# A change to a kernel

A Trainium2 kernel in raw Bass. Each change is traced through the code before it is run; then its result is given, and at the end why.

## The inputs

From the reference program:

~~~python
D_MODEL = 1024
BATCH = 1
SEQ = 256
DEPTH = 1
N_META = 16
CHUNK = 128
PAD_FRONT = CHUNK - N_META
D_MIX = D_MODEL
RET_HEADS = 4
RET_DK = D_MIX // 2 // RET_HEADS
RET_DV = D_MIX // 2 // RET_HEADS
MLSTM_HEADS = 4
MLSTM_DH = D_MIX // 2 // MLSTM_HEADS
CONV_K = 5
N_EXPERTS = 16
EC_CAPACITY = 2
D_FF = 128 * ((8 * D_MODEL // 3 + 127) // 128)
ROPE_BASE = 10000.0
EPS = 1e-6
NEG = -1e30
RET_QK = RET_HEADS * RET_DK
RET_V = RET_HEADS * RET_DV
ML_W = MLSTM_HEADS * MLSTM_DH
N_GATES = 4 * MLSTM_HEADS
PROJ_SIZES = (RET_QK, RET_QK, RET_V, RET_V, ML_W, ML_W, ML_W, ML_W, N_GATES)
PROJ_COLS = sum(PROJ_SIZES)
SPLIT_AT = tuple(int(s) for s in np.cumsum(PROJ_SIZES)[:-1])
CTX_LEN = 256
GRID_W = 64
H_A = 4
DK_A = 128
DV_A = 128
C_A = H_A * DV_A
SHORT_CONV = 5
CHUNK_2 = 64
H_B = 8
N_B = 64
C_B = H_B * N_B
LORA_W = 64
LORA_A = 64
LORA_G = 128
A_COLS = 4 * C_A + 4 * H_A
B_COLS = 3 * C_B + 2 * LORA_W + 2 * LORA_A + LORA_G
IN_COLS = A_COLS + B_COLS + 2 * D_MODEL
def setup_inputs(seed=0):
    out = dict(first_inputs(seed))
    for name, value in second_inputs(seed + 1).items():
        if name != "x":
            out[name + "_2"] = value
    return out
def setup_inputs(seed=0):
    import zlib
    import numpy as np
    out = dict(_drawn_inputs(seed))
    spreads = {}
    factors = {'conv_b': 4.911,
     'ada_b_2': 4.355,
     'norm_mix_g_2': 3.356,
     'norm_ffn_g_2': 2.678,
     'gdn_a_log_2': 3.359,
     'gdn_onorm_g_2': 6.382,
     'rwkv_w2_2': 5.988,
     'rwkv_a0_2': 5.411,
     'rwkv_k_k_2': 16.72,
     'rwkv_k_a_2': 3.621,
     'rwkv_lnx_g_2': 27.5,
     'rwkv_lnx_b_2': 180.083,
     'router_grp_b_2': 196.084,
     'router_exp_b_2': 22.429,
     'c_ctx_2': 2.819}
    for name, (base, spread) in spreads.items():
        noise = np.random.default_rng([zlib.crc32(name.encode()), seed]).standard_normal(out[name].shape)
        drawn = base * np.exp(spread * noise) if base else spread * noise
        out[name] = jnp.asarray(drawn.astype(out[name].dtype))
    for name, factor in factors.items():
        out[name] = (out[name] * factor).astype(out[name].dtype)
    return out
~~~

## The kernel

This version passes the check below. Parts that the changes do not touch are left out, as marked.

~~~python
from contextlib import ExitStack, contextmanager
import concourse.bass as bass
from concourse import mybir
import numpy as np
F32 = mybir.dt.float32
ALU = mybir.AluOpType
ACT = mybir.ActivationFunctionType
AX_X = mybir.AxisListType.X
P = 128
BANK = 512
D = 1024
KT = D // P
SEQ, N_META = 256, 16
TOKS = N_META + SEQ
# ... lines 15 to 18 left out
N_EXP, CAP = 16, 2 * TOKS // 16
SLOT = 64
PAIRS = N_EXP // 2
FF = 2816
FT = FF // P
RING, PIECE = 6, FF
# ... lines 25 to 31 left out
def param_columns():
    at, col = {}, 0
    for batch in PARAMS:
        for name, rows in batch:
            at[name] = col
            col += rows
    return at, col
CONSTS = [("ident", P), ("ones", P), ("half_ones", P), ("tri_le", P), ("tri_ge", P), ("tri_lt", P), ("tri_gt", P),
          ("iota", SLOT)]
CONSTS_A = [("rot", P), ("cos", TOKS), ("sin", TOKS), ("cosq", TOKS), ("sinq", TOKS), ("pos", TOKS), ("posj", 3)]
# ... lines 42 to 48 stand in the diff
    c = {
        "ident": np.eye(P), "ones": np.ones((P, P)), "half_ones": (row // 64 == colm // 64) * 1.0,
        "tri_le": (row <= colm) * 1.0, "tri_ge": (row >= colm) * 1.0,
# ... lines 52 to 54 left out
    half = P // 2
# ... lines 56 to 63 left out
    c["join"] = np.concatenate([*lower, *(m.T for m in lower)], 1) * 1.0
    twice = lambda m: np.concatenate([m[0:C7, 0:C7]] * 2, 0) * 1.0
    c["join7"] = np.concatenate([*(twice(m) for m in lower[:6]), *(twice(m.T) for m in lower[:6])], 1)
# ... lines 67 to 73 stand in the diff
    given, taken = {}, {}
    DBG = debug
    with ExitStack() as ctx:
        def sem(name):
            s = ctx.enter_context(nc.semaphore(name))
            given[name] = 0
            return s
# ... lines 81 to 86 left out
        def up(s, n=1):
            given[s.name] += n
            return n
        def due(eng, s, n=1):
            key = (str(eng.engine), s.name)
            taken[key] = taken.get(key, 0) + n
            return passed(eng, s) + taken[key]
        def own(eng, s):
            return passed(eng, s) + given[s.name]
# ... lines 96 to 110 left out
        def sb(name, cols):
            return ctx.enter_context(nc.sbuf_tensor(name, [P, cols], F32))
        ps = [ctx.enter_context(nc.psum_tensor(f"bank{i}", [P, BANK], F32)) for i in range(8)]
        ring = sb("ring", RING * PIECE)
        landed = [sem(f"slot{i}_landed") for i in range(RING)]
# ... lines 116 to 118 left out
        dve_order, act_order, pool_order = sem("dve_order"), sem("act_order"), sem("pool_order")
# ... lines 120 to 135 left out
        def column_pieces(w, c0, cols, halves=2):
            kts = KT // halves
            return [piece(w[h * kts * P:(h + 1) * kts * P, c0:c0 + cols].rearrange("(k p) c -> p k c", p=P),
                          kts * cols, "p (k c) -> p k c", {"k": kts}) for h in range(halves)]
        def rows_pieces(w, rows_at_once=2):
            n = w.shape[0] // P
            return [piece(w[i * P:min(i + rows_at_once, n) * P, :].rearrange("(k p) c -> p k c", p=P),
                          min(rows_at_once, n - i) * D, "p (k c) -> p k c", {"k": min(rows_at_once, n - i)})
                    for i in range(0, n, rows_at_once)]
        GC = sum(n for _, n in CONSTS)
        cst_all = sb("consts", GC)
        C = {}
        at = 0
        for name, n in CONSTS:
            C[name] = cst_all[:, at:at + n]
# ... lines 151 to 159 stand in the diff
            v = arena[:, top[0]:top[0] + cols]
            top[0] += cols
            assert top[0] <= arena.shape[1], top[0]
            return v.rearrange(shape, **names) if shape else v
        def pc(name, i):
            return prm[:, PCOL[name] + i:PCOL[name] + i + 1]
        mm = nc.tensor.matmul
        ACTV = nc.scalar.activation
        TT, TS, STT = nc.vector.tensor_tensor, nc.vector.tensor_scalar, nc.vector.scalar_tensor_tensor
        ident = C["ident"]
        h1 = ar(3 * D, "p (t d) -> p t d", t=3)
        mixer_floor = top[0]
        cst_a = ar(sum(n for _, n in CONSTS_A))
        at = 0
        for name, n in CONSTS_A:
            C[name] = cst_a[:, at:at + n]
# ... lines 176 to 221 left out
        def norm_act(act, src, tiles, buf=xn):
# ... lines 223 to 225 left out
            for t, (r, _) in enumerate(tiles):
                ACTV(ss[:r, t:t + 1], ss[:r, t:t + 1], ACT.Sqrt, scale=1.0 / D, bias=eps_col[:r, :]).then_inc(norm_std_ready, up(norm_std_ready))
                act.wait_ge(norm_std_ready, own(act, norm_std_ready))
        def norm_dve(dve, src, tiles, dst=xn):
            for t, (r, _) in enumerate(tiles):
# ... lines 231 to 234 left out
                signal = xn_ready if t == len(tiles) - 1 else dve_order
                ins.then_inc(signal, up(signal))
                dve.wait_ge(signal, own(dve, signal))
# ... lines 238 to 272 left out
        JOBS = [("mlstm", h) for h in range(H1)] + [("ret", h) for h in range(H1)]
# ... lines 274 to 278 left out
        def rows_product(pe, views, xT, tiles, base=0):
            n = sum(w.shape[1] for w, _, _, _ in views)
            at = 0
# ... lines 282 to 317 left out
        x_cur_ready, gate_done, hid_done, hid_turned, hidT_ready, y_read = (
# ... lines 319 to 343 left out
        def final_norm_dve(dve, src, dst):
            norm_dve(dve, src, TILES2, u2)
            for t in range(2):
                signal = final_ready if t else dve_order
# ... lines 348 to 351 left out
        x1 = h1[:, 1:3, :]
# ... lines 353 to 511 left out
        sgate_ready, merge_read, m_row_filled, m_row_read = (
            sem(n) for n in ("sgate_ready", "merge_read", "m_row_filled", "m_row_read"))
        top[0] = rwkv_floor
        N_GRP, PER_GRP = 4, 8
        N_EXP2, DE = N_GRP * PER_GRP, 256
        xn2 = ar(2 * D, "p (t d) -> p t d", t=2)
        m5_row = ar(D)
        g_out = ar(D)
        CAP2 = 64
        N_MORE = (2 * SEQ - N_EXP2) // CAP2
        N_TILES = N_EXP2 + N_MORE
        N_PAIRS2 = (N_TILES + 1) // 2
        GROUP = BANK // CAP2
# ... lines 525 to 534 stand in the diff
            C[name] = cst_d[:, at:at + n]
            at += n
        LG = N_GRP + N_EXP2
# ... lines 538 to 545 left out
        quad = ar(4 * 2, "p (n t) -> p n t", n=4)
        wt1, wt2 = quad[:, 2, :], quad[:, 3, :]
        mk1, mk2, mask, place, over = (ar(2 * N_EXP2, "p (t e) -> p t e", t=2) for _ in range(5))
        more, before, upto, delta = (ar(N_EXP2) for _ in range(4))
        owner, owner2 = (ar(N_MORE * N_EXP2, "p (j e) -> p j e", j=N_MORE) for _ in range(2))
        owner_f = ar(N_MORE)
        gsh = ar(2 * 2 * N_GROUPS2, "p (n t g) -> p n t g", n=2, t=2)
# ... lines 553 to 561 stand in the diff
        def moe_piece(e, which):
            w = (A["moe_w_gate_2"], A["moe_w_up_2"], A["moe_w_down_2"])[which].rearrange("g e k f -> (g e) k f")
            return w[bass.ds(e, 1), :, :].rearrange("o (k p) c -> p (o k) c", p=P)
        moe_order = []
        for i in range(N_PAIRS2):
# ... lines 567 to 572 stand in the diff
            n = moe_at[tau, which]
            k = n % len(moe_slots)
            pe.wait_ge(tile_landed[k], tile_count0[k] + 16 * (n // len(moe_slots) + 1))
# ... lines 576 to 580 left out
        summed_ready, out_ready = sem("summed_ready"), sem("out_ready")
        block = ctx.enter_context(nc.Block())
        @block.sync
        def _(sp):
# ... lines 585 to 602 left out
            def issue(lo, hi):
                for n in range(lo, hi):
                    src, view, k, _ = pieces[n]
                    if n >= RING:
                        sp.wait_ge(piece_used, n - RING + 1)
# ... lines 608 to 617 left out
            with looped(sp, LOOPS, PER) as i:
                for b in range(2):
                    for j in range(EXPERT_PIECES):
# ... lines 621 to 625 left out
                        sp.wait_ge(piece_used, i * PER["piece_used"] + n - RING + 1)
# ... lines 627 to 648 left out
            for dst, src in ((router_w[:, :, 0:N_GRP], A["router_grp_2"].rearrange("(k p) e -> p k e", p=P)),
# ... lines 650 to 654 left out
                sp.dma_start(dst, src).then_inc(moe_landed, up(moe_landed, 16))
            owner_of = {}
            for n, (tau, which) in enumerate(moe_order):
# ... lines 658 to 660 left out
                elif which == 0:
                    if tau == N_EXP2:
                        sp.wait_ge(owners_ready, due(sp, owners_ready))
# ... lines 664 to 676 left out
        def _(pool):
# ... lines 678 to 681 left out
            for i in range(8):
                kind = "q" if i < 4 else ""
                dst = (rqT if i < 4 else rkT)[:, i % 4, :]
                nc.gpsimd.tensor_tensor(dst, rot_in[:, i, :], C["cos" + kind], ALU.mult).then_inc(cos_done, up(cos_done))
# ... lines 686 to 688 left out
            for n, (kind, h) in enumerate(JOBS):
                for d in range(2 if kind == "mlstm" else 0):
                    for j, (r, off) in enumerate(TILES):
                        w = weights2[2 * (n % 2) + d][:r, j, off:off + r]
                        pool.wait_ge(masks_asked, due(pool, masks_asked))
                        nc.gpsimd.tensor_tensor(w, w, C["tri_le" if d == 0 else "tri_ge"][:r, :r], ALU.mult).then_inc(masks_done, up(masks_done))
# ... lines 695 to 703 left out
            nc.gpsimd.memset(xsT[:, N_EXP:N_EXP + 2], 0.0).then_inc(pool_order, up(pool_order))
# ... lines 705 to 710 left out
            with looped(pool, LOOPS, PER) as i:
                for b in range(2):
                    pool.wait_ge(piece_used, after_piece(i, b, 2 * KT - 1))
                    nc.gpsimd.tensor_copy(x_cur[b].unsqueeze(1), xsT[:, bass.ds(2 * i + b + 2, 1)]).then_inc(x_cur_ready, up(x_cur_ready))
# ... lines 715 to 728 left out
            for n in range(NC7):
                for d in range(2):
                    pool.wait_ge(ll_copied, due(pool, ll_copied))
                    for s0, s1 in ((0, 1), (1, 5)):
                        full = [P, s1 - s0, 4, C7]
                        nc.gpsimd.tensor_tensor(steps7[d][:, s0:s1], ll[d][:, 1].unsqueeze(1).to_broadcast(full),
                                                join7[:, 1 - d, s0 + 1:s1 + 1].unsqueeze(2).to_broadcast(full), ALU.mult).then_inc(steps7_ready, up(steps7_ready))
                        pool.wait_ge(steps7_ready, own(pool, steps7_ready))
            pool.drain().then_inc(phase_ended, 1)
            pool.wait_ge(phase_ended, phase_end(pool))
            pool.drain().then_inc(phase_ended, 1)
# ... lines 740 to 745 stand in the diff
            act.wait_ge(pad_ready, due(act, pad_ready))
            norm_act(act, h1, TILES)
            ACTV(tmp8, lgam, ACT.Abs).then_inc(act_order, up(act_order))
# ... lines 749 to 796 left out
            for n, (kind, h) in enumerate(JOBS):
                for d in range(2 if kind == "mlstm" else 1):
                    for j, (r, off) in enumerate(TILES):
# ... lines 800 to 802 left out
                        ACTV(w, w, ACT.Exp, scale=-1.0 if kind == "mlstm" else 1.0).then_inc(exps_ready, up(exps_ready))
# ... lines 804 to 829 left out
            act.drain().then_inc(y_read, up(y_read))
            with looped(act, LOOPS, PER) as i:
                for b in range(2):
                    for c, at, n in HID_BANKS:
# ... lines 834 to 837 left out
                        ACTV(hid[0:CAP, at:at + n], ps[c][0:CAP, 0:n], ACT.Silu).then_inc(silu_done, up(silu_done))
# ... lines 839 to 842 left out
                    last.then_inc(y_read, up(y_read))
# ... lines 844 to 959 left out
            def products7_act(n):
                for d in range(2):
                    act.wait_ge(prod7, due(act, prod7))
                    ACTV(ll[d].rearrange("p m q c -> p (m q c)"), ps[4 * d][:, :], ACT.Copy).then_inc(ll_copied, up(ll_copied))
# ... lines 964 to 972 left out
            for n in range(NC7):
                level7_act(0)
                for d in range(2):
                    act.wait_ge(turned7, due(act, turned7))
                    ACTV(bkT[d].rearrange("p m q c -> p (m q c)"), ps[4 * d + 3][:, :], ACT.Copy).then_inc(bkT_copied, up(bkT_copied))
                level7_act(1)
                for d in range(2):
                    act.wait_ge(u0_filled, due(act, u0_filled))
                    ACTV(u0[d], first7(4 * d + 2), ACT.Copy).then_inc(u0_copied, up(u0_copied))
                for i in (2, 3, 4):
                    level7_act(i)
                for d in range(2):
                    act.wait_ge(u7_filled, due(act, u7_filled))
                    ACTV(u7[d], first7(4 * d + 2), ACT.Copy, scale=-1.0).then_inc(u7_copied, up(u7_copied))
# ... lines 987 to 1005 left out
            act.wait_ge(m_row_filled, due(act, m_row_filled))
            for b in range(2):
                last = ACTV(mod_row[:, b * BANK:(b + 1) * BANK], ps[4 + b][:, :], ACT.Copy)
# ... lines 1009 to 1012 left out
            norm_act(act, x1, TILES2, xn2)
            act.wait_ge(m_row_filled, due(act, m_row_filled))
            for b in range(2):
                last = ACTV(m5_row[:, b * BANK:(b + 1) * BANK], ps[2 + b][:, :], ACT.Copy)
# ... lines 1017 to 1019 left out
            ACTV(gp, gp, ACT.Exp).then_inc(exp_ready, up(exp_ready))
            act.wait_ge(exp_ready, own(act, exp_ready))
# ... lines 1022 to 1038 stand in the diff
            nc.vector.memset(eps_col, EPS).then_inc(dve_order, up(dve_order))
            dve.wait_ge(dve_order, own(dve, dve_order))
            nc.vector.memset(small[:, 47:48], 1e-5 * 64).then_inc(dve_order, up(dve_order))
# ... lines 1042 to 1051 left out
            nc.vector.tensor_copy(prm[:, :], ps[7][:, 0:n_params]).then_inc(products_read, up(products_read))
            dve.wait_ge(products_read, own(dve, products_read))
            dve.wait_ge(softplus_out, due(dve, softplus_out))
            STT(lgam, lgam, 0.0, tmp8, ALU.min, ALU.subtract).then_inc(dve_order, up(dve_order))
            dve.wait_ge(dve_order, own(dve, dve_order))
            for k in range(KT):
                dve.wait_ge(xnT_ready, due(dve, xnT_ready))
                TS(uT[:, k, :], ps[k][:, 0:TOKS], pc("mix_norm_g", k), None, ALU.mult).then_inc(dve_order, up(dve_order))
# ... lines 1060 to 1062 left out
            for c in range(8):
                if c % 4 == 0:
                    dve.wait_ge(proj_read, due(dve, proj_read, 5 if c == 0 else 1))
                TS(qkm[:, c, :], conv_in[:, c, 0:TOKS], pc("conv_w", c), pc("conv_b", c), ALU.mult, ALU.add).then_inc(dve_order, up(dve_order))
                dve.wait_ge(dve_order, own(dve, dve_order))
                for j in range(1, 5):
                    signal = conv_in_ready if j == 4 else dve_order
                    STT(qkm[:, c, :], conv_in[:, c, j:j + TOKS], pc("conv_w", 8 * j + c), qkm[:, c, :], ALU.mult, ALU.add).then_inc(signal, up(signal))
                    dve.wait_ge(signal, own(dve, signal))
            dve.wait_ge(proj_ready, due(dve, proj_ready))
            for d in range(2):
                TS(lf_row, ps[2 + d][0:4, 0:TOKS], bias4[:, 2 + d:3 + d], None, ALU.add).then_inc(softplus_in, up(softplus_in))
                dve.wait_ge(softplus_in, own(dve, softplus_in))
                dve.wait_ge(softplus_out, due(dve, softplus_out))
                STT(lf_row, lf_row, 0.0, em_row(d), ALU.min, ALU.subtract).then_inc(dve_order, up(dve_order))
# ... lines 1078 to 1080 left out
                STT(g_row(d), ps[d][0:4, 0:TOKS], bias4[:, d:d + 1], b_row, ALU.add, ALU.subtract).then_inc(dve_order, up(dve_order))
# ... lines 1082 to 1088 left out
            for i in range(8):
                kind = "q" if i < 4 else ""
# ... lines 1091 to 1093 left out
                TT(part, ps[i][:, 0:TOKS], C["sin" + kind], ALU.mult).then_inc(dve_order, up(dve_order))
# ... lines 1095 to 1104 left out
            TS(tmp8, lgam, -1.0, None, ALU.mult).then_inc(dve_order, up(dve_order))
            dve.wait_ge(dve_order, own(dve, dve_order))
            def weigh(n):
                kind, h = JOBS[n]
# ... lines 1109 to 1111 left out
                for d in ways:
                    for j, (r, off) in enumerate(TILES):
                        c0, c1 = reach(j, d) if kind == "mlstm" else (0, TOKS)
                        w = weights2[2 * (n % 2) + d][:r, j, c0:c1]
                        if kind == "mlstm":
                            TS(w, ps[3 + d][:r, c0:c1], gate_cols[:r, j, 4 * d + h:4 * d + h + 1], 0.0, ALU.subtract, ALU.max).then_inc(exps_asked, up(exps_asked))
                            dve.wait_ge(exps_asked, own(dve, exps_asked))
                        else:
                            back = weights2[2 * (n % 2) + 1][:r, j, :]
                            TS(w, C["pos"][:r, :], C["posj"][:r, j:j + 1], 0.0, ALU.subtract, ALU.max).then_inc(dve_order, up(dve_order))
                            dve.wait_ge(dve_order, own(dve, dve_order))
                            TS(back, C["pos"][:r, :], C["posj"][:r, j:j + 1], 0.0, ALU.subtract, ALU.min).then_inc(dve_order, up(dve_order))
                            dve.wait_ge(dve_order, own(dve, dve_order))
                            TS(w, w, lgam[:r, h:h + 1], None, ALU.mult).then_inc(dve_order, up(dve_order))
                            dve.wait_ge(dve_order, own(dve, dve_order))
                            STT(w, back, tmp8[:r, 4 + h:5 + h], w, ALU.mult, ALU.add).then_inc(exps_asked, up(exps_asked))
# ... lines 1128 to 1130 left out
                for d in ways:
                    for j, (r, off) in enumerate(TILES):
# ... lines 1133 to 1135 left out
                        if kind == "mlstm":
                            STT(w[:, c0:c1], ps[j][:r, c0:c1], float(P) ** -0.5, w[:, c0:c1], ALU.mult, ALU.mult).then_inc(masks_asked, up(masks_asked))
# ... lines 1138 to 1144 left out
            def gather_heads(n):
                kind, h = JOBS[n]
# ... lines 1147 to 1209 left out
            for t, (r, _) in enumerate(TILES):
                for half in range(2):
                    cols = slice(half * BANK, (half + 1) * BANK)
                    signal = x_ready if (t, half) == (2, 1) else dve_order
# ... lines 1214 to 1306 left out
            for t, (r, _) in enumerate(TILES):
                for half in range(2):
                    cols = slice(half * BANK, (half + 1) * BANK)
                    signal = x_ready if (t, half) == (2, 1) else dve_order
# ... lines 1311 to 1338 left out
            for b in gdn_in:
# ... lines 1340 to 1342 left out
                signal = pad_ready2 if b is gdn_in[1] else dve_order
# ... lines 1344 to 1490 left out
            for b in shift_in:
                nc.vector.memset(b[:, :, :, 0:1], 0.0).then_inc(dve_order, up(dve_order))
                dve.wait_ge(dve_order, own(dve, dve_order))
                signal = pads7 if b is shift_in[1] else dve_order
# ... lines 1495 to 1645 left out
            for c in range(NCL):
# ... lines 1647 to 1661 left out
                for h in range(2):
                    rows = slice(C7 * h, C7 * (h + 1))
                    ins = TT(blocks(yx7, h), y[rows], var7[rows].unsqueeze(2).to_broadcast([C7, 4, C7]), ALU.mult)
                    signal = y7_ready if h else dve_order
# ... lines 1666 to 1700 left out
            for t in range(2):
                for half in range(2):
                    cols = slice(half * BANK, (half + 1) * BANK)
# ... lines 1704 to 1706 left out
                    TT(x1[:, t, cols], x1[:, t, cols], v, ALU.add).then_inc(dve_order, up(dve_order))
# ... lines 1708 to 1710 left out
            STT(gains2, mods[:, 4 * KT:5 * KT, 0], 1.0, prm[:, PCOL["norm_ffn_g_2"]:PCOL["norm_ffn_g_2"] + KT], ALU.add, ALU.mult).then_inc(dve_order, up(dve_order))
            dve.wait_ge(dve_order, own(dve, dve_order))
            norm_dve(dve, x1, TILES2, xn2)
            for k in range(KT):
                dve.wait_ge(xnT_ready, due(dve, xnT_ready))
                TS(tT[:, k, :], ps[k][:, 0:SEQ], gains2[:, k:k + 1], mods[:, 3 * KT + k, 0:1], ALU.mult, ALU.add).then_inc(tT_ready, up(tT_ready))
                dve.wait_ge(tT_ready, own(dve, tT_ready))
            dve.wait_ge(moe_landed, due(dve, moe_landed, 96))
            dve.wait_ge(logits_ready, due(dve, logits_ready))
            wide_t = lambda v, n: v.unsqueeze(2).to_broadcast([P, 2, n])
            def first_of(dst, cnt, v, best, n):
                TT(dst, v, wide_t(best, n), ALU.is_equal).then_inc(dve_order, up(dve_order))
# ... lines 1723 to 1727 left out
                TS(cnt, cnt, 1.0, None, ALU.is_equal).then_inc(dve_order, up(dve_order))
# ... lines 1729 to 1731 left out
            TT(logits, ps[0][:, 0:2 * LG].rearrange("p (t e) -> p t e", t=2), router_b.unsqueeze(1).to_broadcast([P, 2, LG]), ALU.add).then_inc(dve_order, up(dve_order))
            dve.wait_ge(dve_order, own(dve, dve_order))
            lgrp = logits[:, :, 0:N_GRP]
            nc.vector.tensor_reduce(gmax, lgrp, AX_X, ALU.max).then_inc(dve_order, up(dve_order))
# ... lines 1736 to 1739 left out
            nc.vector.tensor_reduce(psel, gp, AX_X, ALU.add).then_inc(dve_order, up(dve_order))
# ... lines 1741 to 1745 left out
            nc.vector.tensor_reduce(psel, gp, AX_X, ALU.max).then_inc(dve_order, up(dve_order))
            dve.wait_ge(dve_order, own(dve, dve_order))
            first_of(gsel, gcnt, gp, psel, N_GRP)
            TT(comb, logits[:, :, N_GRP:LG].rearrange("p t (g e) -> p t g e", g=N_GRP),
                 gsel.unsqueeze(3).to_broadcast([P, 2, N_GRP, PER_GRP]), ALU.mult).then_inc(dve_order, up(dve_order))
# ... lines 1751 to 1755 left out
            nc.vector.tensor_reduce(max1, ing, AX_X, ALU.max).then_inc(dve_order, up(dve_order))
            dve.wait_ge(dve_order, own(dve, dve_order))
            first_of(sel1, ecnt, ing, max1, PER_GRP)
            STT(rest, sel1, -3.0e38, ing, ALU.mult, ALU.add).then_inc(dve_order, up(dve_order))
            dve.wait_ge(dve_order, own(dve, dve_order))
            nc.vector.tensor_reduce(max2, rest, AX_X, ALU.max).then_inc(dve_order, up(dve_order))
            dve.wait_ge(dve_order, own(dve, dve_order))
            first_of(sel2, ecnt, rest, max2, PER_GRP)
            TT(wt2, max2, max1, ALU.subtract).then_inc(exp_asked, up(exp_asked))
# ... lines 1765 to 1771 left out
            TT(mask, mk1, mk2, ALU.add).then_inc(mask_ready, up(mask_ready))
            dve.wait_ge(mask_ready, own(dve, mask_ready))
            dve.wait_ge(exp_ready, due(dve, exp_ready))
            TS(wt1, wt2, 1.0, None, ALU.add).then_inc(dve_order, up(dve_order))
            dve.wait_ge(dve_order, own(dve, dve_order))
            nc.vector.reciprocal(wt1, wt1).then_inc(dve_order, up(dve_order))
            dve.wait_ge(dve_order, own(dve, dve_order))
            TT(wt1, wt1, psel, ALU.mult).then_inc(dve_order, up(dve_order))
            dve.wait_ge(dve_order, own(dve, dve_order))
            TT(wt2, wt2, wt1, ALU.mult).then_inc(dve_order, up(dve_order))
            dve.wait_ge(dve_order, own(dve, dve_order))
            over_t = lambda v: v.unsqueeze(1).to_broadcast([P, 2, N_EXP2])
            dve.wait_ge(place_filled, due(dve, place_filled))
            counts = ps[1][:, 2 * N_EXP2:3 * N_EXP2]
            nc.vector.tensor_copy(place, ps[1][:, 0:2 * N_EXP2].rearrange("p (t e) -> p t e", t=2))
            TS(more, counts, float(CAP2), None, ALU.is_gt).then_inc(dve_order, up(dve_order))
            dve.wait_ge(dve_order, own(dve, dve_order))
            for j in (2, 3):
                STT(more, counts, float(j * CAP2), more, ALU.is_gt, ALU.add).then_inc(dve_order, up(dve_order))
                dve.wait_ge(dve_order, own(dve, dve_order))
            nc.vector.tensor_tensor_scan(upto, C["ones"][:, 0:N_EXP2], more, 0.0, ALU.mult, ALU.add).then_inc(dve_order, up(dve_order))
            TS(over, place, float(CAP2), None, ALU.is_ge)
# ... lines 1794 to 1796 left out
            TS(delta, before, float(CAP2), float((N_EXP2 - 1) * CAP2), ALU.mult, ALU.add).then_inc(dve_order, up(dve_order))
            TT(place, place, over_t(C["e64"]), ALU.add)
            dve.wait_ge(dve_order, own(dve, dve_order))
            TT(delta, delta, C["e64"], ALU.subtract).then_inc(dve_order, up(dve_order))
# ... lines 1801 to 1803 left out
            TT(place, place, over, ALU.add).then_inc(dve_order, up(dve_order))
            dve.wait_ge(dve_order, own(dve, dve_order))
            TT(mk1, mk1, place, ALU.mult)
# ... lines 1807 to 1814 stand in the diff
            def choose_dve(g):
                n = group_cols(g)
                for t in range(2):
                    last = TS(oh[g % 2][:, t, 0:n], C["iota5"][:, 0:n], gsh[:, 0, t, g:g + 1], None, ALU.is_equal)
                last.then_inc(dve_order, up(dve_order))
                dve.wait_ge(dve_order, own(dve, dve_order))
                for t in range(2):
                    last = STT(oh[g % 2][:, t, 0:n], C["iota5"][:, 0:n], gsh[:, 1, t, g:g + 1], oh[g % 2][:, t, 0:n], ALU.is_equal, ALU.add)
                last.then_inc(onehot_ready, up(onehot_ready))
            def gathered_dve(g, k):
                n = group_cols(g)
                dve.wait_ge(banks_filled, due(dve, banks_filled))
                TS(xg[g % 2][:, k, 0:n], ps[gather_bank(g, k)][:, 0:n], gains2[:, k:k + 1], mods[:, 3 * KT + k, 0:1],
# ... lines 1828 to 1832 left out
            by_tile = lambda v: v.unsqueeze(1).to_broadcast([P, N_MORE, N_EXP2])
            nth = C["iota"][:, 0:N_MORE].unsqueeze(2).to_broadcast([P, N_MORE, N_EXP2])
# ... lines 1835 to 1838 left out
            dve.wait_ge(dve_order, own(dve, dve_order))
            TT(owner, owner, by_tile(C["iota"][:, 0:N_EXP2]), ALU.mult).then_inc(dve_order, up(dve_order))
            dve.wait_ge(dve_order, own(dve, dve_order))
# ... lines 1842 to 1848 stand in the diff
                TT(hid2[0:CAP2, 0:n], hid2[0:CAP2, 0:n], ps[4][CAP2:2 * CAP2, 0:n], ALU.mult).then_inc(hid_done, up(hid_done))
                if g + 1 < N_GROUPS2:
# ... lines 1851 to 1880 stand in the diff
                dve.wait_ge(out_ready, own(dve, out_ready))
        @block.tensor
        def _(pe):
            pe.wait_ge(inputs_landed, due(pe, inputs_landed, 16 * n_inputs_a))
            for i, batch in enumerate(PARAMS):
                n = sum(m for _, m in batch)
                at = PCOL[batch[0][0]]
                last = nc.tensor.transpose(ps[7][:, at:at + n], prm_rows[i][0:n, :], ident[:n, :n])
# ... lines 1889 to 1907 left out
            for i in range(8):
                mm(ps[i][:, 0:TOKS], C["rot"], rot_in[:, i, :], start=True, stop=True).then_inc(products_ready, up(products_ready))
# ... lines 1910 to 1916 left out
            def products(n):
                kind, h = JOBS[n]
# ... lines 1919 to 1927 left out
            def mix(n):
                kind, h = JOBS[n]
                if n >= 1:
                    pe.wait_ge(mixed_read, due(pe, mixed_read))
                pe.wait_ge(masks_done if kind == "mlstm" else weights_ready, due(pe, masks_done if kind == "mlstm" else weights_ready, 6 if kind == "mlstm" else 3))
# ... lines 1933 to 2004 left out
            with looped(pe, LOOPS, PER) as i:
# ... lines 2006 to 2009 left out
                for b in range(2):
# ... lines 2011 to 2032 left out
                    for j in range(FT // 2):
                        w = wait_piece(b, 2 * KT + j)
                        for f in range(2):
                            for row in (0, SLOT):
                                at = f * D + (row // SLOT) * BANK
# ... lines 2038 to 2052 left out
            for u in range(2):
                rows = slice(64 * u, 64 * u + 2)
                for g in range(12):
                    for q in range(2):
                        at = 4 * g + 2 * q
# ... lines 2058 to 2241 left out
            def level7_pe(n, i):
# ... lines 2243 to 2255 left out
                for d in range(2):
                    pe.wait_ge(p7_ready, due(pe, p7_ready))
                    for q in range(4):
# ... lines 2259 to 2262 left out
                        at = 4 + q if i < 4 else q
# ... lines 2264 to 2271 left out
            for n in range(NC7):
# ... lines 2273 to 2299 left out
                for d in range(2):
# ... lines 2301 to 2304 left out
                    for q in range(4):
                        at = slice(q * C7, (q + 1) * C7)
# ... lines 2307 to 2312 left out
                    if c >= NCL:
                        for q in range(4):
                            at = slice((4 + q) * C7, (5 + q) * C7)
# ... lines 2316 to 2352 left out
            def row_of_columns_pe(pe, base, j):
# ... lines 2354 to 2356 left out
                last.then_inc(m_row_filled, up(m_row_filled))
# ... lines 2358 to 2369 left out
            pe.wait_ge(moe_landed, due(pe, moe_landed, 96))
            pe.wait_ge(tT_ready, due(pe, tT_ready, KT))
# ... lines 2372 to 2376 left out
            pe.wait_ge(mask_ready, due(pe, mask_ready))
            mm(ps[1][:, 0:N_EXP2], C["tri_lt"], mask[:, 0], start=True, stop=True)
            mm(ps[1][:, N_EXP2:2 * N_EXP2], C["ones"], mask[:, 0], start=True, stop=False)
            mm(ps[1][:, N_EXP2:2 * N_EXP2], C["tri_lt"], mask[:, 1], start=False, stop=True)
# ... lines 2381 to 2392 stand in the diff
                for t in range(2):
# ... lines 2394 to 2415 stand in the diff
                if i:
                    pe.wait_ge(hid_turned, due(pe, hid_turned, 0))
                for m, tau in enumerate(tiles_of(i)):
                    weights = [wait_tile(pe, tau, which) for which in (0, 1)]
                    for k in range(KT):
                        x = xg[g % 2][:, k, tau % GROUP * CAP2:(tau % GROUP + 1) * CAP2]
                        for which in range(2):
                            last = mm(ps[4][CAP2 * which:CAP2 * (which + 1), m * DE:(m + 1) * DE], x, weights[which][:, k, :],
# ... lines 2424 to 2429 left out
                for f in range(2):
                    for m, tau in enumerate(tiles_of(i)):
                        last = mm(ps[4][:, f * P + m * CAP2:f * P + (m + 1) * CAP2], hid2[0:CAP2, m * DE + f * P:m * DE + (f + 1) * P],
# ... lines 2433 to 2439 stand in the diff
                pe.wait_ge(hid_turned, due(pe, hid_turned))
                downs = [wait_tile(pe, tau, 2) for tau in tiles_of(i)]
                for f in range(2):
                    for half in range(2):
                        for m, w in enumerate(downs):
                            last = mm(ps[6 + half][CAP2 * m:CAP2 * (m + 1), :], hidT2[:, f, CAP2 * m:CAP2 * (m + 1)],
                                      w[:, f, half * BANK:(half + 1) * BANK], start=f == 0, stop=f == 1)
                            if f == 1 and half == 1:
# ... lines 2448 to 2454 stand in the diff
    from concourse.bass_utils import run_bass_kernel_spmd as _run
    nc = _bacc.Bacc("TRN2", target_bir_lowering=False, num_devices=1)
    arrays, args, consts = {}, {}, []
    for name, value in inputs.items():
# ... lines 2459 to 2461 left out
        args[name] = nc.dram_tensor(f"in_{name}", a.shape, F32, kind="ExternalInput").ap()
    for i, a in enumerate(constant_arrays()):
        arrays[f"const_{i}"] = a
        consts.append(nc.dram_tensor(f"const_{i}", a.shape, F32, kind="ExternalInput").ap())
    out = nc.dram_tensor("out", (SEQ, D), F32, kind="ExternalOutput").ap()
    build(nc, args, consts, out)
    r = _run(nc, [arrays], core_ids=[0])
    return r.results[0]["out"].reshape(1, SEQ, D)
~~~

## The check

Each version is built for the chip and then run in the instruction-level simulator with its race detector on. The run must end, and the outputs must be finite and agree with the reference within bounds. A version can fail by a data race, a semaphore race, a deadlock, NaN or inf, wrong values, a read of memory that it has not written, or a refusal by the build. The simulator fills memory that was never written with NaN and refuses most reads of bytes that still belong to an earlier tile.

## Change 1, to the kernel above

~~~diff
--- before.py
+++ after.py
@@ -42,7 +42,7 @@
 CONSTS_B = [("join", 14 * P)]
 C7 = 64
 CONSTS_C = [("join7", 12 * C7), ("tri7", 4 * C7), ("id7", C7)]
-CONSTS_D = [("iota5", BANK), ("e64", 32), ("slot_id", 20), ("g512", 5)]
+CONSTS_D = [("iota5", BANK), ("e64", 32), ("g512", 5)]
 def constant_arrays():
     i = np.arange(P)
     row, colm = i[:, None], i[None, :]
@@ -67,7 +67,7 @@
     c["tri7"] = np.concatenate([twice(c[n]) for n in ("tri_le", "tri_lt", "tri_ge", "tri_gt")], 1)
     c["id7"] = twice(c["ident"])
     along = lambda n, step: np.broadcast_to(step * np.arange(n), (P, n))
-    c |= {"iota5": along(BANK, 1), "e64": along(32, 64), "slot_id": along(20, P) + i[:, None], "g512": along(5, BANK)}
+    c |= {"iota5": along(BANK, 1), "e64": along(32, 64), "g512": along(5, BANK)}
     return [np.concatenate([c[n] for n, _ in group], 1).astype(np.float32)
             for group in (CONSTS, CONSTS_A, CONSTS_B, CONSTS_C, CONSTS_D)]
 def build(nc, A, consts, out, debug=None):
@@ -151,9 +151,11 @@
             at += n
         PCOL, n_params = param_columns()
         prm = sb("params", n_params)
-        arena = sb("arena", 53215 - RING * PIECE - GC - n_params - 64)
+        arena = sb("arena", 53215 - RING * PIECE - GC - n_params - 72)
         small = sb("small", 48)
         owners = ctx.enter_context(nc.sbuf_tensor("owners", [P, 8], mybir.dt.int32))
+        y_at = ctx.enter_context(nc.sbuf_tensor("y_at", [P, 4], mybir.dt.uint32))
+        y_rows = nc.dram_tensor("y_rows", (20 * P, D), F32, kind="Internal").ap()
         eps_col = small[:, 0:1]
         top = [0]
         def ar(cols, shape=None, **names):
@@ -525,10 +527,9 @@
         N_GROUPS2 = (N_TILES + GROUP - 1) // GROUP
         xg = [ar(KT * BANK, "p (k s) -> p k s", k=KT) for _ in range(2)]
         oh = [ar(2 * BANK, "p (t s) -> p t s", t=2) for _ in range(2)]
-        hid2, hidT2, wtmp = ar(2 * DE), ar(2 * P, "p (f s) -> p f s", f=2), ar(SEQ)
-        wT = [ar(SEQ) for _ in range(2)]
+        hid2, hidT2 = ar(2 * DE), ar(2 * P, "p (f s) -> p f s", f=2)
         y2 = [ar(D) for _ in range(2)]
-        grow = ar(4 * SEQ, "p (n t) -> p n t", n=4)
+        picked = xg[1].rearrange("p k s -> p (k s)").rearrange("p (n t d) -> p n t d", n=2, t=2)
         cst_d = ar(sum(n for _, n in CONSTS_D))
         at = 0
         for name, n in CONSTS_D:
@@ -553,9 +554,9 @@
         moe_slots = [ring[:, k * 2048:(k + 1) * 2048] for k in range(8)] + [ar(2048) for _ in range(2)]
         tT = u2x_lat
         N_PHASES_M = N_PHASES_R2 + 2
-        moe_landed, tT_ready, mask_ready, place_filled, quad_ready, rows_filled, rows_copied, owners_ready, y2_ready, wT_ready, added = (
-            sem(n) for n in ("moe_landed", "tT_ready", "mask_ready", "place_filled", "quad_ready", "rows_filled", "rows_copied",
-                             "owners_ready", "y2_ready", "wT_ready", "added"))
+        moe_landed, tT_ready, mask_ready, place_filled, y_at_ready, owners_ready, y2_ready, y_written, picked_landed = (
+            sem(n) for n in ("moe_landed", "tT_ready", "mask_ready", "place_filled", "y_at_ready",
+                             "owners_ready", "y2_ready", "y_written", "picked_landed"))
         m5_ready, moe_used = sem("m5_ready"), sem("moe_used")
         tile_landed = landed + [sem(f"tile{k}_landed") for k in range(RING, len(moe_slots))]
         tile_count0 = [16 * n for n in slot_count] + [0] * (len(moe_slots) - RING)
@@ -567,6 +568,7 @@
             tiles = [tau for tau in (2 * i, 2 * i + 1) if tau < N_TILES]
             moe_order += [(tau, which) for tau in tiles for which in (0, 1)] + [(tau, 2) for tau in tiles]
         moe_at = {piece_: n for n, piece_ in enumerate(moe_order)}
+        y_read_before = 1 + N_EXP
         def tiles_of(i):
             return [tau for tau in (2 * i, 2 * i + 1) if tau < N_TILES]
         def wait_tile(pe, tau, which):
@@ -740,6 +742,16 @@
             pool.wait_ge(phase_ended, phase_end(pool))
             pool.drain().then_inc(phase_ended, 1)
             pool.wait_ge(phase_ended, phase_end(pool))
+            for i in range(N_PAIRS2):
+                pool.wait_ge(y_read, y_read_before + i + 1)
+                pool.wait_ge(y2_ready, due(pool, y2_ready))
+                nc.gpsimd.dma_start(y_rows[i * P:(i + 1) * P, :], y2[i % 2]).then_inc(y_written, up(y_written, 16))
+            pool.wait_ge(y_at_ready, due(pool, y_at_ready))
+            pool.wait_ge(y_written, own(pool, y_written))
+            for n in range(2):
+                for t in range(2):
+                    nc.gpsimd.indirect_dma_start(picked[:, n, t, :], None, y_rows[:, :],
+                                                 bass.IndirectOffsetOnAxis(ap=y_at[:, 2 * n + t:2 * n + t + 1], axis=0)).then_inc(picked_landed, up(picked_landed, 16))
         @block.scalar
         def _(act):
             act.wait_ge(inputs_landed, due(act, inputs_landed, 16 * n_inputs_a))
@@ -1022,17 +1034,15 @@
             act.wait_ge(exp_asked, due(act, exp_asked))
             ACTV(wt2, wt2, ACT.Exp).then_inc(exp_ready, up(exp_ready))
             act.wait_ge(exp_ready, own(act, exp_ready))
-            act.wait_ge(rows_filled, due(act, rows_filled))
-            for b in range(2):
-                last = ACTV(grow[:, 2 * b:2 * b + 2, :].rearrange("p n t -> p (n t)"), ps[b][:, :], ACT.Copy)
-            last.then_inc(rows_copied, up(rows_copied))
             for i in range(N_PAIRS2):
                 n = DE * len(tiles_of(i))
                 act.wait_ge(moe_used, moe_at[tiles_of(i)[-1], 1] + 1)
                 ACTV(hid2[0:CAP2, 0:n], ps[4][0:CAP2, 0:n], ACT.Silu).then_inc(silu_done, up(silu_done))
                 act.wait_ge(moe_used, moe_at[tiles_of(i)[-1], 2] + 1)
+                if i >= 2:
+                    act.wait_ge(y_written, 16 * (i - 1))
                 ACTV(y2[i % 2][:, 0:BANK], ps[6][:, :], ACT.Copy).then_inc(y_read, up(y_read))
-            act.wait_ge(summed_ready, due(act, summed_ready))
+            act.wait_ge(summed_ready, due(act, summed_ready, 2))
             norm_act(act, x1, TILES2, xn2)
         @block.vector
         def _(dve):
@@ -1807,8 +1817,8 @@
             TT(mk2, mk2, place, ALU.mult).then_inc(dve_order, up(dve_order))
             dve.wait_ge(dve_order, own(dve, dve_order))
             nc.vector.tensor_reduce(quad[:, 0, :], mk1, AX_X, ALU.add)
-            nc.vector.tensor_reduce(quad[:, 1, :], mk2, AX_X, ALU.add).then_inc(quad_ready, up(quad_ready))
-            dve.wait_ge(quad_ready, own(dve, quad_ready))
+            nc.vector.tensor_reduce(quad[:, 1, :], mk2, AX_X, ALU.add).then_inc(dve_order, up(dve_order))
+            dve.wait_ge(dve_order, own(dve, dve_order))
             TT(gsh, quad[:, 0:2, :].unsqueeze(3).to_broadcast([P, 2, 2, N_GROUPS2]),
                C["g512"].unsqueeze(1).unsqueeze(1).to_broadcast([P, 2, 2, N_GROUPS2]), ALU.subtract).then_inc(dve_order, up(dve_order))
             dve.wait_ge(dve_order, own(dve, dve_order))
@@ -1842,7 +1852,7 @@
             nc.vector.tensor_reduce(owner_f, owner, AX_X, ALU.add).then_inc(dve_order, up(dve_order))
             dve.wait_ge(dve_order, own(dve, dve_order))
             nc.vector.tensor_copy(owners[:, 0:N_MORE], owner_f).then_inc(owners_ready, up(owners_ready))
-            dve.wait_ge(rows_copied, due(dve, rows_copied))
+            nc.vector.tensor_copy(y_at[:, 0:4], quad[:, 0:2, :].rearrange("p n t -> p (n t)")).then_inc(y_at_ready, up(y_at_ready))
             for i in range(N_PAIRS2):
                 g, n = i // 4, DE * len(tiles_of(i))
                 dve.wait_ge(silu_done, due(dve, silu_done))
@@ -1851,30 +1861,25 @@
                     gathered_dve(g + 1, 2 * (i % 4))
                 dve.wait_ge(hidT_ready, due(dve, hidT_ready))
                 nc.vector.tensor_copy(hidT2, ps[4][:, 0:2 * P].rearrange("p (f s) -> p f s", f=2)).then_inc(hid_turned, up(hid_turned))
-                if i >= 2:
-                    dve.wait_ge(added, i - 1)
-                sid = C["slot_id"][:, i:i + 1]
-                STT(wT[i % 2], grow[:, 0, :], sid, grow[:, 2, :], ALU.is_equal, ALU.mult)
-                STT(wtmp, grow[:, 1, :], sid, grow[:, 3, :], ALU.is_equal, ALU.mult).then_inc(dve_order, up(dve_order))
-                dve.wait_ge(dve_order, own(dve, dve_order))
-                TT(wT[i % 2], wT[i % 2], wtmp, ALU.add).then_inc(wT_ready, up(wT_ready))
                 if g + 1 < N_GROUPS2:
                     gathered_dve(g + 1, 2 * (i % 4) + 1)
                 if i % 4 == 1 and g + 2 < N_GROUPS2:
                     choose_dve(g + 2)
                 dve.wait_ge(moe_used, moe_at[tiles_of(i)[-1], 2] + 1)
+                if i >= 2:
+                    dve.wait_ge(y_written, 16 * (i - 1))
                 nc.vector.tensor_copy(y2[i % 2][:, BANK:D], ps[7][:, :]).then_inc(y2_ready, up(y2_ready))
-            dve.wait_ge(m_row_filled, due(dve, m_row_filled, 3))
             dve.wait_ge(m5_ready, due(dve, m5_ready))
+            dve.wait_ge(picked_landed, due(dve, picked_landed, 64))
             for t in range(2):
-                for half in range(2):
-                    cols = slice(half * BANK, (half + 1) * BANK)
-                    v = y2[t][:, 0:BANK]
-                    TT(v, ps[2 * t + half][:, :], m5_row[:, cols], ALU.mult).then_inc(dve_order, up(dve_order))
-                    dve.wait_ge(dve_order, own(dve, dve_order))
-                    signal = summed_ready if t and half else dve_order
-                    TT(x1[:, t, cols], x1[:, t, cols], v, ALU.add).then_inc(signal, up(signal))
-                    dve.wait_ge(signal, own(dve, signal))
+                TS(picked[:, 0, t, :], picked[:, 0, t, :], wt1[:, t:t + 1], None, ALU.mult).then_inc(dve_order, up(dve_order))
+                dve.wait_ge(dve_order, own(dve, dve_order))
+                STT(picked[:, 0, t, :], picked[:, 1, t, :], wt2[:, t:t + 1], picked[:, 0, t, :], ALU.mult, ALU.add).then_inc(dve_order, up(dve_order))
+                dve.wait_ge(dve_order, own(dve, dve_order))
+                TT(picked[:, 0, t, :], picked[:, 0, t, :], m5_row, ALU.mult).then_inc(dve_order, up(dve_order))
+                dve.wait_ge(dve_order, own(dve, dve_order))
+                TT(x1[:, t, :], x1[:, t, :], picked[:, 0, t, :], ALU.add).then_inc(summed_ready, up(summed_ready))
+                dve.wait_ge(summed_ready, own(dve, summed_ready))
             norm_dve(dve, x1, TILES2, xn2)
             for t in range(2):
                 TT(xn2[:, t, :], xn2[:, t, :], g_out, ALU.mult).then_inc(out_ready, up(out_ready))
@@ -2381,12 +2386,6 @@
             for t in range(2):
                 last = mm(ps[1][:, 2 * N_EXP2:3 * N_EXP2], C["ones"], mask[:, t], start=t == 0, stop=t == 1)
             last.then_inc(place_filled, up(place_filled))
-            pe.wait_ge(quad_ready, due(pe, quad_ready))
-            for n in range(4):
-                for t in range(2):
-                    at = n % 2 * SEQ + t * P
-                    last = mm(ps[n // 2][:, at:at + P], quad[:, n, t:t + 1].to_broadcast([P, P]), ident, start=True, stop=True)
-            last.then_inc(rows_filled, up(rows_filled))
             def gather_pe(g, k):
                 if k == 0:
                     pe.wait_ge(onehot_ready, due(pe, onehot_ready))
@@ -2394,22 +2393,11 @@
                     last = mm(ps[gather_bank(g, k)][:, 0:group_cols(g)], xn2[:, t, k * P:(k + 1) * P], oh[g % 2][:, t, 0:group_cols(g)],
                               start=t == 0, stop=t == 1)
                 last.then_inc(banks_filled, up(banks_filled))
-            def combine_pe(i):
-                pe.wait_ge(wT_ready, due(pe, wT_ready))
-                pe.wait_ge(y_read, due(pe, y_read))
-                pe.wait_ge(y2_ready, due(pe, y2_ready))
-                for t in range(2):
-                    for half in range(2):
-                        last = mm(ps[2 * t + half][:, :], wT[i % 2][:, t * P:(t + 1) * P], y2[i % 2][:, half * BANK:(half + 1) * BANK],
-                                  start=i == 0, stop=i == N_PAIRS2 - 1)
-                signal = added if i < N_PAIRS2 - 1 else m_row_filled
-                last.then_inc(signal, up(signal))
             for k in range(KT):
                 if k >= 3:
                     pe.wait_ge(banks_read, due(pe, banks_read))
                 gather_pe(0, k)
             pe.wait_ge(m5_ready, due(pe, m5_ready))
-            pe.wait_ge(rows_copied, due(pe, rows_copied))
             pe.wait_ge(banks_read, due(pe, banks_read, 3))
             for i in range(N_PAIRS2):
                 g = i // 4
@@ -2433,7 +2421,8 @@
                                   ident[0:CAP2, 0:CAP2], start=True, stop=True)
                 last.then_inc(hidT_ready, up(hidT_ready))
                 if i:
-                    combine_pe(i - 1)
+                    pe.wait_ge(y_read, due(pe, y_read))
+                    pe.wait_ge(y2_ready, due(pe, y2_ready))
                 if g + 1 < N_GROUPS2:
                     pe.wait_ge(banks_read, due(pe, banks_read))
                     gather_pe(g + 1, 2 * (i % 4) + 1)
@@ -2448,7 +2437,6 @@
                                 last.then_inc(moe_used, up(moe_used))
                 if g + 1 < N_GROUPS2:
                     pe.wait_ge(banks_read, due(pe, banks_read))
-            combine_pe(N_PAIRS2 - 1)
 def kernel(**inputs):
     import numpy as _np
     import concourse.bacc as _bacc
~~~

### Trace

1. Hunks in diff order.
 - CONSTS_D and `constant_arrays` drop `slot_id`.
 - The arena loses 8 columns. `y_at` [P,4] uint32 and DRAM `y_rows` (2560, 1024) are added.
 - `wtmp`, `wT` and `grow` go. `picked` becomes a view of `xg[1]`.
 - Semaphores `quad_ready`, `rows_filled`, `rows_copied`, `wT_ready`, `added` go. `y_at_ready`, `y_written`, `picked_landed` come. `y_read_before = 1 + N_EXP`.
 - Pool gains 20 stores of `y2[i % 2]` and four indirect gathers into `picked`.
 - ACT loses the `grow` copies and gains a wait on `y_written`. Its `summed_ready` count becomes 2.
 - DVE writes `y_at`, loses the wT work, gains a wait on `y_written`, and gets a new weighted sum from `picked`.
 - PE loses the quad broadcast and `combine_pe`. Its y_read/y2_ready waits move inline.

2. Space. 53215 columns are 212860 bytes, against about 208 KiB. Beyond ring, constants, params and arena, 72 columns are reserved; small 48 + owners 8 + y_at 4 = 60, or 64 if `y_at` is padded to 32 bytes. The MoE phase frees 256 + 512 + 1024 + 20 columns. Other phases' peaks are in left-out lines; 8 columns is a small loss.

3. Row indices. N_MORE = (512-32)//64 = 7, N_TILES = 39, N_PAIRS2 = 20, N_GROUPS2 = 5. PE puts tile tau in rows 64·m of banks 6/7, so pair i stores slot s of tau at row 128i + 64m + s = 64·tau + s. `place` gets `C["e64"]`, so the quad values count in the same units. Is every row of `y_rows` written? i = 0..19 writes 0..2559. At i = 19 only tau = 38 exists and rows 64..127 of banks 6/7 keep pair 18's finite values. No unwritten bytes are stored. Values below 2560 convert exactly from fp32 to uint32.

4. `y_at` columns are n·2+t from `"p n t -> p (n t)"`, and the gather takes `2 * n + t`. `quad[:, 0:2, :]` was waited through `dve_order`. Pool waits `y_at_ready` before the gather. n = 0 pairs with `wt1`, n = 1 with `wt2`, as rows 0/2 and 1/3 of `grow` did. The values agree.

5. Does `picked` overwrite live `xg[1]`? xg[1] serves groups 1 and 3; group 3 is tiles 24..31, pairs 12..15. Pool's gathers follow y2_ready of pair 19, which follows `moe_used` of pair 19, and PE matmuls complete in program order. Group 4 uses xg[0]. Size: 8·512 = 4096 = 2·2·1024. The alias closes.

6. y_read counts. ACT's drain gives 1, and the expert loop gives one per expert, 16, so 17 precede the MoE phase if no left-out line adds more. Pool waits 17+i+1 and one y2_ready per trip, so both halves of `y2[i % 2]` are written before store i. The gathers wait `own(pool, y_written)` = 320, the full total of 20 stores, so the DRAM read is ordered after all writes. DVE waits `picked_landed` 64, the full four. `IndirectOffsetOnAxis` is issued from gpsimd, as indirect DMA needs, and touches no PSUM.

7. Are the removed PE waits missed? Banks 0..3 lose their combine writers. Gather 0 still waits `onehot_ready`, produced after the old quad point, and `m5_ready` and `banks_read` remain. Banks 6/7 at pair i are written only after `pe.wait_ge(y_read...)` and `y2_ready` for i-1, which stand before the down matmuls. `gather_bank` is in left-out lines. `m5_row` is still behind DVE's `m5_ready`; the old m_row_filled wait of 3 included the last combine, which no longer exists.

8. Deadlock? DVE at i = 2 needs y_written ≥ 16, which needs store 0, which needs y_read 18 and y2_ready 1, both given in pair 0. At i = 10 it needs 144 = nine stores, pairs 0..8. At i = 19 it needs 288 = 18 stores, pairs 0..17. Each is supplied by an earlier pair. No cycle.

9. Tail. DVE gives summed_ready twice and ACT waits for 2. `norm_act` overwrites xn2 only after that; PE's gathers from xn2 ended before group 4's use. Every step on `picked[:, 0, t, :]` is followed by its own wait. Shapes are [P,1024] with [P,1] scalars. This is sound.

10. Reuse of y2. Pool has, per trip:
 `nc.gpsimd.dma_start(y_rows[i * P:(i + 1) * P, :], y2[i % 2]).then_inc(y_written, up(y_written, 16))`
and nothing in the loop waits for y_written. ACT and DVE have `wait_ge(y_written, 16 * (i - 1))`. Question: at i = 2, can the 16 come from something other than store 0?
 - Store 1 is issued once y_read is 19 and y2_ready is 2. Neither depends on store 0 having landed, since the y_written wait starts at i = 2.
 - PE's pair 2 needs y_read and y2_ready of pair 1 only, so ACT and DVE can reach the i = 2 wait with stores 0 and 1 both in flight.
 - Store 1's increments go to the same semaphore.

11. Does sharing one queue close it? The Trainium skill's page "DMA: Bandwidth & Descriptors" says the 16 increments of a DMA on the Pool queue are +1 writes from 16 engines that finish independently. It warns that two DMAs in flight on one semaphore let a wait for a multiple of 16 pass before the earlier has fully landed, and asks for one semaphore per in-flight slot. On the Pool queue all 16 engines post, and per-engine ordering does not help: engine 0 may post for stores 0 and 1 while engine 15 has posted none, and the sum reaches 16. ACT then writes `y2[0][:, 0:BANK]` and DVE the other half while engine 15 still reads y2[0] for store 0.

12. Middle trip: at i = 10 the wait is for 144. Stores 0..8 should have landed, but store 9, issued after y2_ready 10, can be in flight with store 8. Its increments can make up the missing part. Last trip: 288, with stores 17 and 18. The pattern holds for all 18 waits on each of two engines. The ring slots, by contrast, use `landed[k]` per slot. The final waits at 320 and 64 are full totals and safe.

13. Weighing. Indices, aliasing, PE waits and the cycle test close. The remaining fault is the intermediate wait on `y_written`, a wait that different DMAs' increments can meet. It is met first at pair 2. The overwrite of y2 under a store is its consequence. Timing makes store 0 probably long finished, so values would likely be right; a detector that judges order should object to the semaphore first. The doubt is whether the simulator treats stores on one Pool queue as ordered in completion, in which case the version would pass. The forecast is a semaphore race.

Verdict before the run: it fails with a semaphore race (chance of passing: 36 in 100).

### Result

The version failed with a semaphore race.

~~~text
SemaphoreRace: Activation (I-2329) waits for semaphore $240 y_written >= 16, which can be met by Pool (I-1198) (incremented it to 16) and also by Pool (I-1201) (incremented it to 32): on hardware the wait may pass after either.
~~~

## Trying a fix

Steps 10 to 13 found this. Activation's I-2329 is the wait at i = 2 for `y_written` >= 16; Pool's I-1198 (to 16) and I-1201 (to 32) are stores 0 and 1. Each `y2` slot needs its own semaphore, on ACT and DVE alike.

~~~diff
--- before.py
+++ after.py
@@ -555,7 +555,8 @@
         tT = u2x_lat
         N_PHASES_M = N_PHASES_R2 + 2
-        moe_landed, tT_ready, mask_ready, place_filled, y_at_ready, owners_ready, y2_ready, y_written, picked_landed = (
+        y_written = [sem(f"y{k}_written") for k in range(2)]
+        moe_landed, tT_ready, mask_ready, place_filled, y_at_ready, owners_ready, y2_ready, picked_landed = (
             sem(n) for n in ("moe_landed", "tT_ready", "mask_ready", "place_filled", "y_at_ready",
-                             "owners_ready", "y2_ready", "y_written", "picked_landed"))
+                             "owners_ready", "y2_ready", "picked_landed"))
         m5_ready, moe_used = sem("m5_ready"), sem("moe_used")
         tile_landed = landed + [sem(f"tile{k}_landed") for k in range(RING, len(moe_slots))]
@@ -746,7 +747,8 @@
                 pool.wait_ge(y_read, y_read_before + i + 1)
                 pool.wait_ge(y2_ready, due(pool, y2_ready))
-                nc.gpsimd.dma_start(y_rows[i * P:(i + 1) * P, :], y2[i % 2]).then_inc(y_written, up(y_written, 16))
+                nc.gpsimd.dma_start(y_rows[i * P:(i + 1) * P, :], y2[i % 2]).then_inc(y_written[i % 2], up(y_written[i % 2], 16))
             pool.wait_ge(y_at_ready, due(pool, y_at_ready))
-            pool.wait_ge(y_written, own(pool, y_written))
+            for s in y_written:
+                pool.wait_ge(s, own(pool, s))
             for n in range(2):
                 for t in range(2):
@@ -1041,5 +1043,5 @@
                 act.wait_ge(moe_used, moe_at[tiles_of(i)[-1], 2] + 1)
                 if i >= 2:
-                    act.wait_ge(y_written, 16 * (i - 1))
+                    act.wait_ge(y_written[i % 2], 16 * (i // 2))
                 ACTV(y2[i % 2][:, 0:BANK], ps[6][:, :], ACT.Copy).then_inc(y_read, up(y_read))
             act.wait_ge(summed_ready, due(act, summed_ready, 2))
@@ -1868,5 +1870,5 @@
                 dve.wait_ge(moe_used, moe_at[tiles_of(i)[-1], 2] + 1)
                 if i >= 2:
-                    dve.wait_ge(y_written, 16 * (i - 1))
+                    dve.wait_ge(y_written[i % 2], 16 * (i // 2))
                 nc.vector.tensor_copy(y2[i % 2][:, BANK:D], ps[7][:, :]).then_inc(y2_ready, up(y2_ready))
             dve.wait_ge(m5_ready, due(dve, m5_ready))
~~~

Before pair i, `i // 2` stores have used its slot, so `16 * (i // 2)` counts exactly those. Store i needs `y_read` and `y2_ready` of pair i, so it is ordered after both waits. The gathers wait for 160 on each semaphore. The change freed five semaphores and added three; one more should fit. What remains in doubt is a hidden second fault, in the indirect gathers or in the left-out bank choice. Chance of passing: 83 in 100.

The patched version passed the check.

The run confirms that `y_written`, split by `i % 2` with waits for `16 * (i // 2)`, passes the whole check; the patched version was not run on a chip. The patch cures the fault. Nothing of the change is given up: stores from the two `y2` slots may still overlap, and Pool waits for both totals of 160 before the gathers. A semaphore for each slot is not the only cure: Pool could instead wait for each store to land before it issues the next, at the cost of that overlap.

## Why change 1 failed

The rule comes from the message and from the Trainium skill's page "DMA: Bandwidth & Descriptors": increments of two DMAs in flight on one semaphore can fill a count together, and the page asks for one semaphore per in-flight slot. An increment that a wait does not count is safe when it is ordered after the wait or after the increments that the wait counts; for the wait at i = 2, store 1's increments are ordered after neither.

Before the change no printed DMA read `y2`. PE read it in `combine_pe(i - 1)`, ahead of the down products whose `moe_used` ACT and DVE awaited before writing.

The fault could give wrong values on a chip: the page records stale data from such sharing on trn2, and here a store could send overwritten bytes to `y_rows`. No run here shows this in this kernel.

The trace in hindsight. The forecast was right. Steps 10 and 11 decided it, and the 18 waits per engine in step 12 (i = 2 to 19) recount correctly. The result settles step 13's doubt: the checker does not treat stores on one Pool queue as completing in order. Step 2's arena peaks, step 6's base of 17 for `y_read` and step 7's `gather_bank` rested on left-out lines; the patched version keeps all three and passes, so they hold in the simulator.

To carry over. When several DMAs raise one semaphore, check at each wait for less than the full total whether every increment that it does not count is ordered after the wait or after the increments that it counts. If one is ordered after neither, order it so or give each buffer in flight its own semaphore.
